# Tail of the final RMSNorm: GpSimd's second output tile moved and split into halves, and the wait chain of the last tile's first half rearranged

A Trainium2 kernel in raw Bass, reviewed for correctness before it was run.

## The reference

~~~python
import jax, jax.numpy as jnp
from jax import lax
import numpy as np
D_MODEL = 1024
BATCH = 1
SEQ = 1024
DEPTH = 1
D_MIX = D_MODEL
D_CONV = D_MIX // 2
N_CONV_HEADS = 8
CONV_WIDTH = 31
D_POOL = D_MIX - D_CONV
POOL_WINDOWS = (2, 4, 8, 16)
N_POOL_GROUPS = len(POOL_WINDOWS)
POOL_GROUP_DIM = D_POOL // N_POOL_GROUPS
D_IN = 2 * D_CONV + D_POOL
D_FF = 2816
FFN_CONV_WIDTH = 3
EPS = 1e-6
kernel_name = "hybrid_conformer_pool_convffn_block"
def _rmsnorm(x, g):
    xf = x.astype(jnp.float32)
    y = xf * lax.rsqrt(jnp.mean(xf * xf, axis=-1, keepdims=True) + EPS)
    return (y * g.astype(jnp.float32)).astype(x.dtype)
def _layernorm(x, g, b):
    xf = x.astype(jnp.float32)
    mu = jnp.mean(xf, axis=-1, keepdims=True)
    xc = xf - mu
    var = jnp.mean(xc * xc, axis=-1, keepdims=True)
    y = xc * lax.rsqrt(var + EPS) * g.astype(jnp.float32) + b.astype(jnp.float32)
    return y.astype(x.dtype)
def _causal_dwconv(x, w, b):
    k, c = w.shape
    y = lax.conv_general_dilated(
        x, w[:, None, :].astype(x.dtype), window_strides=(1,),
        padding=((k - 1, 0),), dimension_numbers=("NWC", "WIO", "NWC"),
        feature_group_count=c)
    return y + b
def _conformer_conv_mixer(a_val, a_gate, conv_w, conv_b, ln_g, ln_b):
    h = a_val * jax.nn.sigmoid(a_gate)
    h = _causal_dwconv(h, conv_w, conv_b)
    h = _layernorm(h, ln_g, ln_b)
    return jax.nn.silu(h)
def _multiscale_pool_mixer(xb, pool_w, pool_scale):
    bsz, s, _ = xb.shape
    xg = xb.reshape(bsz, s, N_POOL_GROUPS, POOL_GROUP_DIM).astype(jnp.float32)
    cs = jnp.cumsum(xg, axis=1)
    pos = jnp.arange(1, s + 1, dtype=jnp.float32)
    outs = []
    for gi, w in enumerate(POOL_WINDOWS):
        c = cs[:, :, gi]
        lag = jnp.pad(c[:, : s - w], ((0, 0), (w, 0), (0, 0)))
        cnt = jnp.minimum(pos, float(w))[None, :, None]
        outs.append((c - lag) / cnt - xg[:, :, gi])
    d = jnp.stack(outs, axis=2).astype(xb.dtype)
    y = jnp.einsum("bsgc,gcd->bsgd", d, pool_w).reshape(bsz, s, D_POOL)
    return y * pool_scale
def setup_inputs(seed: int = 0) -> dict:
    key = jax.random.key(seed)
    ks = jax.random.split(key, 17)
    f32 = jnp.float32
    L = DEPTH
    def nrm(k, shape, scale):
        return jax.random.normal(k, shape, f32) * scale
    return {
        "x": jax.random.normal(ks[0], (BATCH, SEQ, D_MODEL), f32),
        "norm_mix_g": 1.0 + nrm(ks[1], (L, D_MODEL), 0.05),
        "w_in": nrm(ks[2], (L, D_MODEL, D_IN), D_MODEL ** -0.5),
        "conv_a_w": nrm(ks[3], (L, CONV_WIDTH, D_CONV), CONV_WIDTH ** -0.5),
        "conv_a_b": nrm(ks[4], (L, D_CONV), 0.02),
        "ln_a_g": 1.0 + nrm(ks[5], (L, D_CONV), 0.05),
        "ln_a_b": nrm(ks[6], (L, D_CONV), 0.02),
        "pool_w": nrm(ks[7], (L, N_POOL_GROUPS, POOL_GROUP_DIM, POOL_GROUP_DIM), POOL_GROUP_DIM ** -0.5),
        "pool_scale": 1.0 + nrm(ks[8], (L, D_POOL), 0.1),
        "w_out": nrm(ks[9], (L, D_MIX, D_MODEL), D_MIX ** -0.5),
        "norm_ffn_g": 1.0 + nrm(ks[10], (L, D_MODEL), 0.05),
        "w_up": nrm(ks[11], (L, D_MODEL, 2 * D_FF), D_MODEL ** -0.5),
        "conv_f_w": nrm(ks[12], (L, FFN_CONV_WIDTH, D_FF), FFN_CONV_WIDTH ** -0.5),
        "conv_f_b": nrm(ks[13], (L, D_FF), 0.02),
        "w_down": nrm(ks[14], (L, D_FF, D_MODEL), D_FF ** -0.5),
        "norm_final_g": 1.0 + nrm(ks[15], (D_MODEL,), 0.05),
    }
def reference(x, norm_mix_g, w_in, conv_a_w, conv_a_b, ln_a_g, ln_a_b, pool_w,
              pool_scale, w_out, norm_ffn_g, w_up, conv_f_w, conv_f_b, w_down,
              norm_final_g):
    for l in range(DEPTH):
        h = _rmsnorm(x, norm_mix_g[l])
        proj = h @ w_in[l]
        a_val, a_gate, b_in = jnp.split(proj, [D_CONV, 2 * D_CONV], axis=-1)
        ya = _conformer_conv_mixer(a_val, a_gate, conv_a_w[l], conv_a_b[l],
                                   ln_a_g[l], ln_a_b[l])
        yb = _multiscale_pool_mixer(b_in, pool_w[l], pool_scale[l])
        x = x + jnp.concatenate([ya, yb], axis=-1) @ w_out[l]
        h = _rmsnorm(x, norm_ffn_g[l])
        gate, val = jnp.split(h @ w_up[l], 2, axis=-1)
        gate = _causal_dwconv(gate, conv_f_w[l], conv_f_b[l])
        x = x + (jax.nn.silu(gate) * val) @ w_down[l]
    return _rmsnorm(x, norm_final_g)
_drawn_inputs = setup_inputs
def setup_inputs(seed=0):
    import zlib
    import numpy as np
    out = dict(_drawn_inputs(seed))
    spreads = {}
    factors = {'conv_a_b': 3.925, 'ln_a_b': 7.258, 'conv_f_b': 6.64}
    for name, (base, spread) in spreads.items():
        noise = np.random.default_rng([zlib.crc32(name.encode()), seed]).standard_normal(out[name].shape)
        drawn = base * np.exp(spread * noise) if base else spread * noise
        out[name] = __import__('jax').numpy.asarray(drawn.astype(out[name].dtype))
    for name, factor in factors.items():
        out[name] = (out[name] * factor).astype(out[name].dtype)
    return out
~~~

## The kernel before

This version passed the check below.

Parts that the change does not touch are left out, as marked.

~~~python
from contextlib import ExitStack
import concourse.bass as bass
from concourse import mybir
P = 128
BANK = 512
F32 = mybir.dt.float32
F32R = mybir.dt.float32r
ALU = mybir.AluOpType
ACT = mybir.ActivationFunctionType
def hybrid_block(nc, x, norm_mix_g, w_in, conv_a_w, conv_a_b, ln_a_g, ln_a_b, pool_w, pool_scale,
                 w_out, norm_ffn_g, w_up, conv_f_w, conv_f_b, w_down, norm_final_g, out):
    _, SEQ, D = x.shape
    DEPTH, TAPS, D_CONV = conv_a_w.shape
    GROUPS, GDIM = pool_w.shape[1:3]
    D_FF = w_down.shape[1]
    FTAPS = conv_f_w.shape[1]
    WINDOWS = (2, 4, 8, 16)
    EPS = 1e-6
    KT = D // P
    TT = SEQ // P
    HALF = SEQ // 2
    HT = TT // 2
    CT = D_CONV // P
    FT = D_FF // P
    CHUNKS = FT // 2
# ... lines 26 to 39 left out
    CONV_SLOT = 3
    SLOT, J = {}, {}
    SLOTS = {
# ... lines 43 to 51 left out
    PE_ORDER = [
# ... lines 53 to 64 left out
    J_CONST, J_GAIN = J["const",], J["gain",]
    J_T1, J_OUT, J_T2 = ([J[kind, m] for m in range(TT)] for kind in ("t1", "out", "t2"))
    J_IN = [J["in", n] for n in range(2 * CT + GROUPS)]
    J_POOL = [J["pool", n] for n in range(GROUPS)]
    J_LN, J_BACK = ([[J[kind, h, b] for b in range(2)] for h in range(2)] for kind in ("ln", "back"))
    FACTORS = 7
    REST = (T1, T2, T3, T4, B22)
    LAST = CHUNKS - 1
    BLOCKS = [("up", 0, B11), ("up", 1, B11), ("up", 0, B21), ("up", 1, B21)]
# ... lines 74 to 82 left out
    STREAM = [key for i in range(LAST) for key in mixed(i)]
# ... lines 84 to 94 left out
    BLOCK = {key: n for n, key in enumerate(BLOCKS)}
    FIRST_LO = 4
    RING_W = 6
    EARLY = RING_W + 2
# ... lines 99 to 110 left out
    def part_slot(i, p):
        return (2 if p else 1) if i % 2 else (0 if p else 3)
    def down_slot(m):
        return (m + 3) % 4
    def part_count(i, k, p):
        return 14 * i + 2 * k + p + 1
    IN_COLS = (0, D_CONV, W2, D_CONV + W2, 2 * D_CONV + W2, 2 * D_CONV)
    OUT_ROWS = (0, 2, 6, 4)
    U_OUT = len(IN_COLS)
    U_FFN = U_OUT + len(OUT_ROWS)
    W_SLOT = (0, 1, 2, 0, 1, 2, 0, 1, 2, 3)
    POOL_UNITS = 3
    def half_count(q, t):
        return 2 * t + q + 1 if q < 2 else 2 * q + t + 1
    with ExitStack() as ctx:
        def sb(name, shape, dt=F32):
            return ctx.enter_context(nc.sbuf_tensor(name, shape, dt))
        def sem(name):
            return ctx.enter_context(nc.semaphore(name))
        ROWS = TAPS + 4
        BIAS, LN_G, LN_B, SCALE = range(TAPS, ROWS)
        HEAD = (TAPS + 1) * CT
        FROWS = (FTAPS + 1) * FT
        REST_ROWS = FROWS + (ROWS - TAPS - 1) * CT
        RING = 8
        def shared(name, shape, dt):
            with nc.sbuf_tensor(name, shape, dt) as view:
# ... lines 138 to 142 left out
        with ExitStack() as mixer:
            def early(name, shape, dt=F32):
                return mixer.enter_context(nc.sbuf_tensor(name, shape, dt))
# ... lines 146 to 149 left out
            with nc.sbuf_tensor("pw_hi", [P, GROUPS, P], F32R) as pw_hi:
                with nc.sbuf_tensor("pw_lo", [P, GROUPS, P], F32R) as pw_lo:
# ... lines 152 to 169 left out
        with nc.sbuf_tensor("last_hi", [P, SEQ], F32R) as last_hi:
            with nc.sbuf_tensor("unused", [P, SEQ], F32):
                with nc.sbuf_tensor("junk", [P, 2, SEQ], F32) as junk:
# ... lines 173 to 197 left out
        IN, FFN, FINAL, LN = range(4)
# ... lines 199 to 248 left out
        WHOLE = (FT - 2, FT - 1)
# ... lines 250 to 255 left out
        PART_INTO = ((0, 0), (0, 1), (1, 1), (1, 0), (0, 0), (1, 1), (0, 1))
        PART_BEFORE = (4, 6, 5, 3, 0, 2, 1)
        slot = [ctx.enter_context(nc.psum_tensor(f"slot{s}", [P, 2 * BANK], F32)) for s in range(4)]
# ... lines 259 to 340 left out
        first_lo = sem("first_lo")
        factor_done = sem("factor_done")
        p1_copied = sem("p1_copied")
        sum_step = sem("sum_step")
        a22_copied = sem("a22_copied")
        a22_hi_done = sem("a22_hi_done")
        a22_ready = sem("a22_ready")
        s1_sum = sem("s1_sum")
        s1_hi_done = sem("s1_hi_done")
        s1_ready = sem("s1_ready")
        s2_sum = sem("s2_sum")
        s2_hi_done = sem("s2_hi_done")
        s2_ready = sem("s2_ready")
        s3_part = sem("s3_part")
        s3_sum = sem("s3_sum")
        s3_hi_done = sem("s3_hi_done")
        s3_ready = sem("s3_ready")
        s4_part = sem("s4_part")
        s4_sum = sem("s4_sum")
        s4_hi_done = sem("s4_hi_done")
        s4_ready = sem("s4_ready")
        out_ready = sem("out_ready")
        half_sum_done = sem("half_sum_done")
        half_gained = sem("half_gained")
        half_scaled = sem("half_scaled")
        pool_out_ready = sem("pool_out_ready")
        scaled = sem("scaled")
        POOL_TILES = (2, HT)
        def out_count(m):
            return sum(k not in POOL_TILES for k in range(m + 1))
        HI_PIECES = [
            ("t1", 0, 1), ("t1", 0, 0), ("t1", 1, 1), ("t1", 1, 0), ("t1", 2, 0), ("t1", 3, 0), ("t1", 2, 1),
            ("t1", 3, 1), ("t1", 4), ("t1", 5), ("t1", 6), ("t1", 7), ("diff", 0), ("ya", 0, 0), ("ya", 0, 1),
            ("diff", 1), ("yb", 0), ("ya", 0, 2), ("ya", 0, 3), ("yb", 1), ("diff", 2), ("diff", 3), ("yb", 2),
            ("yb", 3), ("t2", 0), ("t2", 1), ("ya", 1, 0), ("ya", 1, 1), ("ya", 1, 2), ("ya", 1, 3), ("t2", 2),
            ("t2", 3)]
        LO_PIECES = [
            ("t1", 1, 0), ("t1", 0, 0), ("t1", 2, 0), ("t1", 3, 0), ("t1", 0, 1), ("t1", 3, 1), ("t1", 1, 1),
            ("t1", 2, 1), ("t1", 4), ("t1", 5), ("t1", 6), ("t1", 7), ("diff", 0), ("ya", 0, 0), ("ya", 0, 1),
            ("diff", 1), ("yb", 0), ("ya", 0, 2), ("ya", 0, 3), ("yb", 1), ("diff", 2), ("diff", 3), ("yb", 2),
            ("yb", 3), ("t2", 0), ("t2", 1), ("ya", 1, 0), ("ya", 1, 1), ("ya", 1, 2), ("ya", 1, 3), ("t2", 2),
            ("t2", 3)]
        HI_DONE = {piece: n + 1 for n, piece in enumerate(HI_PIECES)}
        LO_DONE = {piece: n + 1 for n, piece in enumerate(LO_PIECES)}
        JOINED = {(0, 0): 1, (0, 1): 1, (1, 0): 2, (1, 1): 2, (2, 0): 3, (2, 1): 3, (3, 0): 4, (3, 1): 4}
        LIGHT = {(0, 0): 5, (0, 1): 20, (1, 0): 11, (2, 0): 11, (1, 1): 12, (3, 0): 10, (2, 1): 14, (3, 1): 14}
        FIRST_TAPS = [(0, 0), (0, 1), (1, 0), (1, 1), (2, 0), (2, 1), (3, 0), (3, 1)]
        PRODUCTS = [
            (0, 0, 2, 3), (0, 0, 1, 2), (0, 0, 3, 5), (0, 1, 1, 4), (0, 1, 5, 6), (0, 1, 9, 10), (0, 1, 7, 8),
            (0, 1, 4, 5), (0, 1, 6, 7), (0, 1, 10, 11), (0, 1, 8, 9), (0, 1, 13, 14), (0, 1, 12, 13),
            (0, 1, 11, 12), (0, 1, 15, 17), (1, 0, 2, 3), (1, 0, 1, 2), (0, 1, 14, 15), (0, 1, 17, 18),
            (1, 0, 3, 5), (1, 0, 7, 8), (1, 0, 5, 7), (0, 1, 18, 20), (1, 0, 8, 10), (1, 1, 2, 3), (1, 1, 1, 2),
            (2, 0, 1, 2), (1, 0, 10, 11), (2, 0, 4, 5), (2, 0, 3, 4), (2, 0, 2, 3), (1, 1, 3, 4), (2, 0, 5, 6),
            (2, 0, 7, 8), (2, 1, 1, 2), (2, 0, 8, 9), (2, 0, 6, 7), (1, 1, 5, 7), (2, 0, 10, 11), (1, 1, 4, 5),
            (2, 0, 9, 10), (3, 0, 2, 3), (3, 0, 1, 2), (3, 0, 3, 5), (1, 1, 7, 8), (3, 1, 1, 2), (3, 0, 7, 8),
# ... lines 396 to 399 left out
        ADDS = [
# ... lines 401 to 416 left out
        WINDOW_STEPS = [sum(2 * (k + 1) for k in range(g, GROUPS)) for g in range(GROUPS)]
# ... lines 418 to 452 left out
        def _(sp):
            def load_x(m):
                sp.dma_start(x_sb[:, m, :], x_rows[:, m, :]).then_inc(x_loaded[m], 16)
            def load_gain(src):
                sp.dma_start(gain[:, :], src.broadcast_to([P, D])).then_inc(gain_loaded, 16)
            def load_unit(q):
# ... lines 459 to 464 left out
                else:
                    src = w_out_v[:, OUT_ROWS[q - U_OUT]:OUT_ROWS[q - U_OUT] + 2, :]
                sp.dma_start(whole(raw[:, q % 2, :], q < U_OUT), src).then_inc(raw_loaded[q % 2], 16)
            def load_half(q, t):
                at = IN_COLS[q] + t * P
                sp.dma_start(half_of(raw[:, q, :], True, t), w_in_v[:, :, at:at + P]).then_inc(half_loaded[2 * q + t], 16)
            def load_gate(f):
                if f > 1:
# ... lines 473 to 504 left out
            load_half(1, 1)
            def load_rows(dst, at, src):
                rows = src.rearrange("r (c p) -> (r c) p", p=P)
                n = rows.shape[0]
                sp.dma_start(dst[at:at + n, :], rows).then_inc(consts_loaded, 16)
                return at + n
            load_rows(head_rows, load_rows(head_rows, 0, conv_a_w[0]), conv_a_b)
# ... lines 512 to 517 left out
            sp.wait_ge(pe_done, J_POOL[-1] + 1)
            load_gain(norm_ffn_g)
            sp.wait_ge(lo_done, 2 * (U_FFN - POOL_UNITS) - 2)
            load_up(0)
            sp.wait_ge(lo_done, 2 * (U_FFN - POOL_UNITS))
            load_gate(1)
            load_value(1, 0)
            load_value(1, 1)
            for j in range(CT):
                for h in range(2):
                    sp.wait_ge(conv_done[h], JOINED[j, h])
                load_x(HT + j)
            load_up(2)
            load_down(0, 0)
            load_down(0, 1)
            for i in range(1, LAST):
                load_up(2 * i + 1)
                load_down(i, 0)
                load_down(i, 1)
                load_up(2 * i + 2)
            load_up(FT - 1)
            load_down(LAST, 0)
            load_down(LAST, 1)
            sp.wait_ge(pe_done, J["up", FT - 1, B22] + 1)
            sp.dma_start(final_gain[:, :], norm_final_g.rearrange("(a d) -> a d", a=1).broadcast_to([P, D]))\
              .then_inc(final_gain_loaded, 16)
            for m in range(TT - 2):
                if m in POOL_TILES:
                    sp.wait_ge(pool_out_ready, POOL_TILES.index(m) + 1)
                else:
                    sp.wait_ge(out_ready, out_count(m))
                sp.dma_start(out_rows[:, m, :], raw[:, m % 4 // 2, (m % 2) * D:(m % 2 + 1) * D])\
                  .then_inc(stored[m % 4], 16)
            for c in range(2):
                sp.wait_ge(out_ready, out_count(TT - 3) + 1 + c)
                sp.dma_start(out_rows[:, TT - 2, c * BANK:(c + 1) * BANK],
                             raw[:, 1, c * BANK:(c + 1) * BANK]).then_inc(stored[2], 16)
            for c in range(2):
                if c == 0:
                    sp.wait_ge(half_scaled, 1)
                else:
                    sp.wait_ge(out_ready, out_count(TT - 3) + 3)
                sp.dma_start(out_rows[:, TT - 1, c * BANK:(c + 1) * BANK],
                             raw[:, 1, D + c * BANK:D + (c + 1) * BANK]).then_inc(stored[3], 16)
            for b in range(4):
                sp.wait_ge(stored[b], 16 * (3 if b >= 2 else 2))
        @block.gpsimd
        def _(pool):
            nc.gpsimd.memset(ident[:, :], 0.0).then_inc(ident_ready, 1)
            pool.wait_ge(ident_ready, 1)
            nc.gpsimd.affine_select(out=ident[:, :], in_=ident[:, :], compare_op=ALU.not_equal, fill=1.0,
                                    base=0, pattern=[[-1, P]], channel_multiplier=1).then_inc(ident_ready, 1)
            nc.gpsimd.memset(eps[:, :], EPS).then_inc(small_ready, 1)
            for t in range(WINDOWS[-1]):
                nc.gpsimd.memset(inv_count[:, t:t + 1], 1.0 / (t + 1)).then_inc(small_ready, 1)
            def half_lo(q, t):
                s = W_SLOT[q]
                pool.wait_ge(hi_done, half_count(q, t))
                nc.gpsimd.tensor_tensor(half_of(w_lo[s][:, :], True, t), half_of(raw[:, q % 2, :], True, t),
                                        half_of(w_hi[s][:, :].bitcast(F32), True, t),
                                        ALU.subtract).then_inc(lo_pool_done, 1)
            def window(g, b):
                before = sum(WINDOW_STEPS[k] - (WINDOW_STEPS[k + 1] if k + 1 < GROUPS else 0) for k in range(g + 1, GROUPS))
                if b == 0:
                    pool.wait_ge(tokens_ready, GROUPS - g)
                if g == GROUPS - 1:
                    if b == 0:
                        pool.wait_ge(u_done, CT)
                elif b == (g + 1) % 2:
                    pool.wait_ge(d_step, 3 * (GROUPS - 1 - g))
                w, dst = 2 ** b, tmp[:, b % 2, :]
                src = tmp[:, (b + 1) % 2, :] if b else tokens[:, g, :]
                if before + b:
                    pool.wait_ge(window_step, before + 2 * b)
                nc.gpsimd.tensor_tensor(dst[:, w:SEQ], src[:, w:SEQ], src[:, 0:SEQ - w],
                                        ALU.add).then_inc(window_step, 1)
                nc.gpsimd.tensor_copy(dst[:, 0:w], src[:, 0:w]).then_inc(window_step, 1)
            def add(j, h, s):
                n = product_count[j, h, s]
# ... lines 597 to 652 left out
            def part_factors_12(i):
                pool.wait_ge(down_loaded[0], 16 * (i + 1))
                pool.wait_ge(block_lo, lo_count(BLOCK["part", i, 0]))
                nc.gpsimd.tensor_tensor(part_weights(5), down_raw(1), down_raw(0), ALU.subtract).then_inc(part_factor, 1)
                if i == 0:
                    pool.wait_ge(sum_step, sum_count(1, V0))
                pool.wait_ge(part_factor, 4 * i + 1)
                pool.wait_ge(down_loaded[1], 16 * (i + 1))
                nc.gpsimd.tensor_tensor(part_weights(1), down_raw(3), part_weights(5), ALU.subtract).then_inc(part_factor, 1)
            def part_factors_34(i):
                nc.gpsimd.tensor_tensor(part_weights(2), down_raw(3), down_raw(1), ALU.subtract).then_inc(part_factor, 1)
                pool.wait_ge(block_lo, lo_count(BLOCK["part", i, 1]))
                nc.gpsimd.tensor_tensor(part_weights(3), down_raw(2), part_weights(1), ALU.subtract).then_inc(part_factor, 1)
            half_lo(0, 0)
            half_lo(1, 0)
# ... lines 668 to 783 left out
                low("part", i, 1)
                part_factors_34(i)
                low("up", fu, T4)
                low("part", i, 2)
                low("up", fu, B22)
                low("part", i, 3)
                low("up", fv, B11)
                factor(fv, T1)
                low("part", i, 4)
                low("up", fv, T1)
                factor(fv, T2)
                factor(fv, T3)
                if i < LAST - 1:
                    low("part", i, 5)
                low("up", fv, T2)
                if i < LAST - 1:
                    low("part", i, 6)
                low("up", fv, T3)
                low("up", fv, B21)
                factor(fv, T4)
                low("up", fv, T4)
                low("up", fv, B22)
            low("part", LAST - 1, 5)
            low("part", LAST - 1, 6)
            for b in range(4):
                low("down", LAST, b)
            pool.wait_ge(final_gain_loaded, 16)
            for n, m in enumerate(POOL_TILES):
                at = m % 2 * D
                if m >= HT:
                    pool.wait_ge(stored[m % 4], 16)
                pool.wait_ge(scaled, n + 1)
                nc.gpsimd.tensor_tensor(raw[:, m % 4 // 2, at:at + D], x_sb[:, m, :], final_gain[:, :],
                                        ALU.mult).then_inc(pool_out_ready, 1)
        @block.scalar
        def _(act):
            def norm_std(row, m):
                n = row * TT + m + 1
                if row == IN:
                    act.wait_ge(x_loaded[m], 16)
                act.wait_ge(squares_done, n - 1)
                squares = (prod[:, 2 * (m % 2):2 * (m % 2) + 2, :].rearrange("p a n -> p (a n)") if row == IN
                           else tmp[:, m % 2, :] if row == FFN else junk[:, m % 2, :])
                src = slot[down_slot(m)][:, :] if row == FINAL else x_sb[:, m, :]
                nc.scalar.activation(squares, src, ACT.Square,
                                     accum_out=sumsq[:, row, m:m + 1]).then_inc(squares_done, 1)
                act.wait_ge(squares_done, n)
                nc.scalar.activation(std[:, row, m:m + 1], sumsq[:, row, m:m + 1], ACT.Sqrt,
                                     bias=eps[:, 0:1], scale=1.0 / D).then_inc(std_done, 1)
            def transposed_hi(n, m, rows=slice(0, KT)):
                act.wait_ge(pe_done, n + 1)
                nc.scalar.activation(act_hi[:, rows, m * P:(m + 1) * P],
                                     slot_of(n)[:, :].rearrange("p (k n) -> p k n", k=KT)[:, rows, :],
                                     ACT.Copy).then_inc(act_hi_done, 1)
            def half_hi(q, t):
                s, columns = W_SLOT[q], q < U_OUT
                last_user = {(3, 0): J_IN[0], (3, 1): J_IN[2], (4, 0): J_IN[1], (4, 1): J_IN[3], (5, 0): J_IN[4], (5, 1): J_IN[6]}
                for b in range(2):
                    last_user |= {(6, b): J_IN[7], (7, b): J_IN[9], (8, b): J_IN[2 * CT + 3]}
                if q < 2:
                    act.wait_ge(half_loaded[2 * q + t], 16)
# ... lines 845 to 850 left out
                nc.scalar.activation(half_of(w_hi[s][:, :], columns, t),
                                     half_of(raw[:, q % 2, :], columns, t), ACT.Copy).then_inc(hi_done, 1)
            act.wait_ge(small_ready, 1)
            nc.scalar.activation(warm[:, :], eps[:, :], ACT.Sqrt)
# ... lines 855 to 858 left out
            def consts_out(b):
                consts = slot_of(J_CONST)
                if b == 0:
                    act.wait_ge(pe_done, J_CONST + 1)
                    nc.scalar.activation(chan_head[:, :], consts[:, 0:HEAD], ACT.Copy).then_inc(chan_ready, 1)
                else:
                    nc.scalar.activation(chan_rest[:, :], consts[:, BANK:BANK + REST_ROWS],
                                         ACT.Copy).then_inc(chan_ready, 1)
            def first_sigmoid():
                act.wait_ge(gate_half_done, 2)
# ... lines 869 to 871 left out
            def pool_w_hi():
                act.wait_ge(pool_w_loaded, 16)
                act.wait_ge(normed, TT)
                nc.scalar.activation(pw_hi[:, :, :], pw_raw, ACT.Copy).then_inc(pw_done, 1)
            def gate_sigmoid(j):
                n = J_IN[2 * j + 1]
# ... lines 878 to 882 left out
            def pool_tokens(g):
                n = J_IN[2 * CT + GROUPS - 1 - g]
                act.wait_ge(pe_done, n + 1)
                a = HALF if g == 1 else 0
                nc.scalar.activation(tokens[:, g, a:SEQ], slot_of(n)[:, a:SEQ], ACT.Copy).then_inc(tokens_ready, 1)
            def pool_tokens_half():
                n = J_IN[2 * CT + 2]
# ... lines 890 to 905 left out
            def product(j, h, s):
# ... lines 907 to 917 left out
                nc.scalar.activation(prod[:, (n - 1) % RING, a - h * HALF:HALF], u[:, j, a - s:(h + 1) * HALF - s],
                                     ACT.Copy, scale=chan_col(j, TAPS - 1 - s)).then_inc(product_done, 1)
            def products(j, h, first, end):
                for s in range(first, end):
# ... lines 922 to 929 left out
            def ln_z(h, i):
# ... lines 931 to 933 left out
                nc.scalar.activation(conv[:, h, i, :], slot_of(J_LN[h][i // 2])[:, bank], ACT.Identity,
                                     bias=shift[:, a + i:a + i + 1],
                                     scale=rstd[:, LN, a + i:a + i + 1]).then_inc(z_done, 1)
            def ln_silu(h, j):
                n = J_BACK[h][j // 2]
# ... lines 939 to 943 left out
                nc.scalar.activation(act_hi[:, j, h * HALF:(h + 1) * HALF], y,
                                     ACT.Copy).then_inc(act_hi_done, 1)
            def diff_hi(n):
                g = GROUPS - 1 - n
# ... lines 948 to 951 left out
                act.wait_ge(d_step, 3 * (n + 1))
                nc.scalar.activation(act_hi[:, CT + g, :], tokens[:, g, :], ACT.Copy).then_inc(act_hi_done, 1)
            def pool_output(n):
                g = GROUPS - 1 - n
                act.wait_ge(pe_done, J_POOL[n] + 1)
                nc.scalar.activation(act_hi[:, CT + g, :], slot_of(J_POOL[n])[:, :], ACT.Copy,
                                     scale=chan_col(g, SCALE)).then_inc(act_hi_done, 1)
            def block_high(*key):
                n = BLOCK[key]
# ... lines 961 to 985 left out
                else:
                    act.wait_ge(pe_done, block_used(block_before(n)))
                nc.scalar.activation(block_at(n, 0), block_raw(n), ACT.Copy).then_inc(block_hi, 1)
            def a22_high(m):
                q, cols, pair = tile_of(m)
# ... lines 991 to 995 left out
            def s1_high(m):
                q, cols, pair = tile_of(m)
                act.wait_ge(s1_sum, q + 1)
                nc.scalar.activation(act_hi[:, 0:HT, cols], act_lo_f[:, 0:HT, cols], ACT.Copy).then_inc(s1_hi_done, 1)
            def s2_high(m):
                q, cols, pair = tile_of(m)
                act.wait_ge(s2_sum, q + 1)
                nc.scalar.activation(sums[:, q, S2, 0], sums_f[:, q, S2, 1], ACT.Copy).then_inc(s2_hi_done, 1)
            def s3_high(m):
                q, cols, pair = tile_of(m)
                act.wait_ge(s3_sum, q + 1)
                nc.scalar.activation(sums[:, q, S3, 0], sums_f[:, q, S3, 1], ACT.Copy).then_inc(s3_hi_done, 1)
            def s4_high(m):
                q, cols, pair = tile_of(m)
                act.wait_ge(s4_sum, q + 1)
                nc.scalar.activation(sums[:, q, S4, 0], sums_f[:, q, S4, 1], ACT.Copy).then_inc(s4_hi_done, 1)
            def t2_std(m):
                act.wait_ge(x1_done, m + 1)
# ... lines 1014 to 1016 left out
            def p1_copy(f):
                act.wait_ge(pe_done, J["up", f, B11] + 1)
                if f >= 2:
                    g = 0 if f == 2 else f - 1
                    act.wait_ge(sum_step, sum_count(g, V0))
                nc.scalar.activation(u2_buf(f), slot[gate_slot(f)][:, 0:BANK], ACT.Copy).then_inc(p1_copied, 1)
            def last_tap(f):
                act.wait_ge(pe_done, J["up", f, B21] + 1)
# ... lines 1025 to 1035 left out
            def gv_high(f):
                act.wait_ge(gated, f + 1)
                if f == FT - 2:
                    act.wait_ge(pe_done, J["up", FT - 1, B22] + 1)
                nc.scalar.activation(gv_bufs(f)[0], gv_bufs(f)[2], ACT.Copy).then_inc(gv_hi_done, 1)
            def a11_high(i):
                act.wait_ge(gated, 2 * i + 1)
                if i:
                    act.wait_ge(pe_done, J["part", i - 1, 0, 1] + 1)
                nc.scalar.activation(a11_hi[:, :], even_f[:, 0:HALF], ACT.Copy).then_inc(a11_hi_done, 1)
            def d3_high(i):
                act.wait_ge(d3_sum, i + 1)
                nc.scalar.activation(s34_hi[:, 0, :], s34_f[:, 0, :], ACT.Copy).then_inc(d3_hi_done, 1)
            def odd_high(i):
                act.wait_ge(gated, 2 * i + 2)
                nc.scalar.activation(odd_hi[:, :], odd_f[:, :], ACT.Copy).then_inc(odd_hi_done, 1)
            def d12_high(i):
                act.wait_ge(d2_sum, i + 1)
                if i == 0:
                    act.wait_ge(pe_done, J["up", 2, B11] + 1)
                nc.scalar.activation(s12_hi[:, :, :], s12_f[:, :, :], ACT.Copy).then_inc(d12_hi_done, 1)
            def d4_high(i):
                act.wait_ge(d4_sum, i + 1)
                nc.scalar.activation(s34_hi[:, 1, :], s34_f[:, 1, :], ACT.Copy).then_inc(d4_hi_done, 1)
            def high(f, k):
                block_high("up", f, k)
# ... lines 1062 to 1313 left out
                    a11_high(i + 1)
                    d3_high(i + 1)
                    high_run(i, 17, 18)
                    p1_copy(fv)
                    high_run(i, 18, 21)
                    high_run(i + 1, 0, 2)
                    last_tap(fv)
                    high_run(i + 1, 2, 6)
                else:
                    high_run(i, 17, 18)
                    p1_copy(fv)
                    high_run(i, 18, 21)
                    down_high(LAST, 0)
                    down_high(LAST, 1)
                    last_tap(fv)
                    down_high(LAST, 2)
                    gv_high(fu)
                    down_high(LAST, 3)
                    silu(fv)
                    gv_high(fv)
            nc.scalar.activation(warm_end[:, :], eps[:, :], ACT.Sqrt)
            act.wait_ge(gv_lo_done, len(WHOLE))
            for m in range(TT - 1):
                act.wait_ge(x2_done, m + 1)
                norm_std(FINAL, m)
                if m in POOL_TILES:
                    act.wait_ge(rstd_done, 2 * TT + m + 1)
                    nc.scalar.activation(x_sb[:, m, :], slot[down_slot(m)][:, :], ACT.Copy,
                                         scale=rstd[:, FINAL, m:m + 1]).then_inc(scaled, 1)
            def half_squares(c, total):
                if c == 0:
                    act.wait_ge(half_gained, 1)
                else:
                    act.wait_ge(x2_done, TT + c)
                act.wait_ge(squares_done, 3 * TT - 1 + c)
                cols = slice(c * BANK, (c + 1) * BANK)
                nc.scalar.activation(junk[:, 1, cols], slot[down_slot(TT - 1)][:, cols], ACT.Square, accum_out=total).then_inc(squares_done, 1)
            first_sum, first_mean = sumsq[:, IN, 0:1], std[:, IN, 0:1]
            half_squares(0, first_sum)
            act.wait_ge(squares_done, 3 * TT)
            nc.scalar.activation(first_mean, first_sum, ACT.Identity, bias=eps[:, 0:1], scale=1.0 / D)\
              .then_inc(half_sum_done, 1)
            half_squares(1, sumsq[:, FINAL, TT - 1:TT])
            act.wait_ge(squares_done, 3 * TT + 1)
            act.wait_ge(half_sum_done, 1)
            nc.scalar.activation(std[:, FINAL, TT - 1:TT], sumsq[:, FINAL, TT - 1:TT], ACT.Sqrt,
                                 bias=first_mean, scale=1.0 / D).then_inc(std_done, 1)
            act.wait_ge(rstd_done, 3 * TT)
            nc.scalar.activation(raw[:, 1, D:D + BANK], raw[:, 1, D:D + BANK], ACT.Copy,
                                 scale=rstd[:, FINAL, TT - 1:TT]).then_inc(half_scaled, 1)
        @block.vector
        def _(dve):
            def norm_apply(row, m):
                n = row * TT + m + 1
                if row == IN and m >= 2:
                    dve.wait_ge(pe_done, J_T1[m - 2] + 1)
                dve.wait_ge(std_done, n)
                nc.vector.reciprocal(rstd[:, row, m:m + 1], std[:, row, m:m + 1]).then_inc(rstd_done, 1)
                dve.wait_ge(rstd_done, n)
                if row == FINAL:
                    dve.wait_ge(final_gain_loaded, 16)
                elif row == FFN:
                    dve.wait_ge(gain_loaded, 16)
                else:
                    dve.wait_ge(gain_made, 1)
                if row == FINAL:
                    if m >= 4:
                        dve.wait_ge(stored[m % 4], 16)
                    dst, done = raw[:, m % 4 // 2, (m % 2) * D:(m % 2 + 1) * D], out_ready
                else:
                    dst, done = tmp[:, m % 2, :], normed
                g = final_gain if row == FINAL else gain
                src = slot[down_slot(m)][:, :] if row == FINAL else x_sb[:, m, :]
                nc.vector.scalar_tensor_tensor(dst, src, rstd[:, row, m:m + 1], g[:, :],
                                               ALU.mult, ALU.mult).then_inc(done, 1)
            def gain_out():
                dve.wait_ge(pe_done, J_GAIN + 1)
                nc.vector.tensor_copy(gain[:, :].rearrange("p (q c) -> p c q", c=KT),
                                      slot_of(J_GAIN)[:, :].rearrange("p (c q) -> p c q", c=KT)).then_inc(gain_made, 1)
            def transposed_lo(n, m, count, rows=slice(0, KT)):
                dve.wait_ge(act_hi_done, count)
                cols = slice(m * P, (m + 1) * P)
# ... lines 1396 to 1449 left out
            def make_u(j, half=None):
# ... lines 1451 to 1454 left out
                nc.vector.tensor_tensor(u[:, j, a:e], slot_of(J_IN[2 * j])[:, a:e], tmp[:, j % 2, a:e],
                                        ALU.mult).then_inc(u_half_done if half == 0 else u_done, 1)
            def pool_difference(g):
                n = GROUPS - 1 - g
# ... lines 1459 to 1463 left out
                nc.vector.tensor_tensor(edge[:, 0:w - 1], sums[:, 0:w - 1], inv_count[:, 0:w - 1],
                                        ALU.mult).then_inc(d_step, 1)
                nc.vector.scalar_tensor_tensor(tokens[:, g, w - 1:SEQ], sums[:, w - 1:SEQ], 1.0 / w,
                                               tokens[:, g, w - 1:SEQ], ALU.mult, ALU.subtract)\
# ... lines 1468 to 1481 left out
            def ln_shift(h, b):
                a, n = h * HT + 2 * b, 2 * h + b + 1
                dve.wait_ge(ln_std_done, n)
                nc.vector.reciprocal(rstd[:, LN, a:a + 2], std[:, LN, a:a + 2]).then_inc(ln_rstd_done, 1)
                dve.wait_ge(ln_rstd_done, n)
                for i in range(a, a + 2):
                    nc.vector.tensor_scalar(shift[:, i:i + 1], mean_var[:, i, 0:1], rstd[:, LN, i:i + 1], -1.0,
                                            ALU.mult, ALU.mult).then_inc(ln_shift_done, 1)
            def ya_lo(h, j):
                cols = slice(h * HALF, (h + 1) * HALF)
# ... lines 1492 to 1509 left out
            def yb_lo(n):
                g = GROUPS - 1 - n
                dve.wait_ge(act_hi_done, HI_DONE["yb", n])
                nc.vector.scalar_tensor_tensor(act_lo[:, CT + g, :], slot_of(J_POOL[n])[:, :],
                                               chan_col(g, SCALE), act_hi[:, CT + g, :].bitcast(F32),
                                               ALU.mult, ALU.subtract).then_inc(act_lo_done, 1)
            def s3_begin(m):
                q, cols, pair = tile_of(m)
# ... lines 1518 to 1587 left out
            def gate(f):
                t, ps = gv_bufs(f)[2], slot[gate_slot(f)]
                dve.wait_ge(last_tap_done, f + 1)
                for s in (1, 2):
                    if s == 2:
                        dve.wait_ge(gate_one, f + 1)
                    nc.vector.scalar_tensor_tensor(t[:, s:SEQ], ps[:, 0:SEQ - s],
                                                   fchan_col(f, FTAPS - 1 - s), t[:, s:SEQ],
                                                   ALU.mult, ALU.add).then_inc(gate_one if s == 1 else gate_taps, 1)
            def gate_times_value(f):
                t = gv_bufs(f)[2]
                dve.wait_ge(gate_silu, f + 1)
                dve.wait_ge(sum_step, sum_count(f, V0))
                nc.vector.tensor_tensor(t, t, slot[value_slot(f)][:, :], ALU.mult).then_inc(gated, 1)
            def gv_low(f):
                hi, lo, t = gv_bufs(f)
                dve.wait_ge(gv_hi_done, WHOLE.index(f) + 1)
                nc.vector.tensor_tensor(lo, t, hi.bitcast(F32), ALU.subtract).then_inc(gv_lo_done, 1)
            def d3_make(i):
# ... lines 1607 to 1648 left out
            def add_down(m):
                dve.wait_ge(pe_done, J["down", LAST, m] + 1)
                dve.wait_ge(part_added, part_count(LAST - 1, 6, 1))
                ps = slot[down_slot(m)][:, :]
                nc.vector.tensor_tensor(ps, x_sb[:, m, :], ps, ALU.add).then_inc(x2_done, 1)
            def add_pair(i, k, p):
                h, c = PART_INTO[k]
# ... lines 1656 to 1941 left out
            def add_half(c):
# ... lines 1943 to 1945 left out
                ps = slot[down_slot(TT - 1)][:, cols]
                nc.vector.tensor_tensor(ps, x_sb[:, TT - 1, cols], ps, ALU.add).then_inc(x2_done, 1)
            def final_scale(m):
                dve.wait_ge(std_done, 2 * TT + m + 1)
                nc.vector.reciprocal(rstd[:, FINAL, m:m + 1], std[:, FINAL, m:m + 1]).then_inc(rstd_done, 1)
            def gain_first_half():
                dve.wait_ge(x2_done, TT)
                dve.wait_ge(stored[3], 16)
                nc.vector.tensor_tensor(raw[:, 1, D:D + BANK], slot[down_slot(TT - 1)][:, 0:BANK], final_gain[:, 0:BANK],
# ... lines 1955 to 1984 left out
        def _(pe):
# ... lines 1986 to 2091 left out
            LAST_TILE = (7, 7)
# ... lines 2093 to 2375 left out
_INS = ["x", "norm_mix_g", "w_in", "conv_a_w", "conv_a_b", "ln_a_g", "ln_a_b", "pool_w", "pool_scale",
        "w_out", "norm_ffn_g", "w_up", "conv_f_w", "conv_f_b", "w_down", "norm_final_g"]
def kernel(**inputs):
# ... lines 2379 to 2384 left out
    for name in _INS:
        a = np.ascontiguousarray(inputs[name])
        arrays[f"in_{name}"] = a
        args.append(nc.dram_tensor(f"in_{name}", a.shape, mybir.dt.from_np(a.dtype), kind="ExternalInput").ap())
    out = nc.dram_tensor("out_0", inputs["x"].shape, F32, kind="ExternalOutput").ap()
# ... lines 2390 to 2393 left out
~~~

## The change

The final normalisation shares output tiles between VectorE and GpSimd. The change moves GpSimd's second tile from 4 to 5 and handles it as two 512-column parts, so that ScalarE's scaling, GpSimd's gain multiply and the store can overlap. For the last tile, ScalarE starts the sum of squares of the first half as soon as the residual add has produced it. The wait for VectorE's gain product moves down to the in-place scaling that consumes it.

~~~diff
--- before.py
+++ after.py
@@ -364,9 +364,11 @@
         half_gained = sem("half_gained")
         half_scaled = sem("half_scaled")
         pool_out_ready = sem("pool_out_ready")
         scaled = sem("scaled")
-        POOL_TILES = (2, HT)
+        POOL_TILES = (2, TT - 3)
+        def pool_parts(m):
+            return (slice(0, D),) if m < HT else (slice(0, BANK), slice(BANK, D))
         def out_count(m):
             return sum(k not in POOL_TILES for k in range(m + 1))
         HI_PIECES = [
             ("t1", 0, 1), ("t1", 0, 0), ("t1", 1, 1), ("t1", 1, 0), ("t1", 2, 0), ("t1", 3, 0), ("t1", 2, 1),
@@ -541,10 +543,16 @@
             sp.wait_ge(pe_done, J["up", FT - 1, B22] + 1)
             sp.dma_start(final_gain[:, :], norm_final_g.rearrange("(a d) -> a d", a=1).broadcast_to([P, D]))\
               .then_inc(final_gain_loaded, 16)
             for m in range(TT - 2):
+                if m == POOL_TILES[1]:
+                    for c, cols in enumerate(pool_parts(m)):
+                        sp.wait_ge(pool_out_ready, 2 + c)
+                        sp.dma_start(out_rows[:, m, cols], raw[:, m % 4 // 2, (m % 2) * D + c * BANK:(m % 2) * D + (c + 1) * BANK])\
+                          .then_inc(stored[m % 4], 16)
+                    continue
                 if m in POOL_TILES:
-                    sp.wait_ge(pool_out_ready, POOL_TILES.index(m) + 1)
+                    sp.wait_ge(pool_out_ready, 1)
                 else:
                     sp.wait_ge(out_ready, out_count(m))
                 sp.dma_start(out_rows[:, m, :], raw[:, m % 4 // 2, (m % 2) * D:(m % 2 + 1) * D])\
                   .then_inc(stored[m % 4], 16)
@@ -559,9 +567,9 @@
                     sp.wait_ge(out_ready, out_count(TT - 3) + 3)
                 sp.dma_start(out_rows[:, TT - 1, c * BANK:(c + 1) * BANK],
                              raw[:, 1, D + c * BANK:D + (c + 1) * BANK]).then_inc(stored[3], 16)
             for b in range(4):
-                sp.wait_ge(stored[b], 16 * (3 if b >= 2 else 2))
+                sp.wait_ge(stored[b], 16 * (3 if b >= 1 else 2))
         @block.gpsimd
         def _(pool):
             nc.gpsimd.memset(ident[:, :], 0.0).then_inc(ident_ready, 1)
             pool.wait_ge(ident_ready, 1)
@@ -807,15 +815,18 @@
             low("part", LAST - 1, 6)
             for b in range(4):
                 low("down", LAST, b)
             pool.wait_ge(final_gain_loaded, 16)
-            for n, m in enumerate(POOL_TILES):
+            parts_done = 0
+            for m in POOL_TILES:
                 at = m % 2 * D
                 if m >= HT:
                     pool.wait_ge(stored[m % 4], 16)
-                pool.wait_ge(scaled, n + 1)
-                nc.gpsimd.tensor_tensor(raw[:, m % 4 // 2, at:at + D], x_sb[:, m, :], final_gain[:, :],
-                                        ALU.mult).then_inc(pool_out_ready, 1)
+                for cols in pool_parts(m):
+                    parts_done += 1
+                    pool.wait_ge(scaled, parts_done)
+                    nc.gpsimd.tensor_tensor(raw[:, m % 4 // 2, at + cols.start:at + cols.stop], x_sb[:, m, cols],
+                                            final_gain[:, cols], ALU.mult).then_inc(pool_out_ready, 1)
         @block.scalar
         def _(act):
             def norm_std(row, m):
                 n = row * TT + m + 1
@@ -1337,15 +1348,13 @@
                 act.wait_ge(x2_done, m + 1)
                 norm_std(FINAL, m)
                 if m in POOL_TILES:
                     act.wait_ge(rstd_done, 2 * TT + m + 1)
-                    nc.scalar.activation(x_sb[:, m, :], slot[down_slot(m)][:, :], ACT.Copy,
-                                         scale=rstd[:, FINAL, m:m + 1]).then_inc(scaled, 1)
+                    for cols in pool_parts(m):
+                        nc.scalar.activation(x_sb[:, m, cols], slot[down_slot(m)][:, cols], ACT.Copy,
+                                             scale=rstd[:, FINAL, m:m + 1]).then_inc(scaled, 1)
             def half_squares(c, total):
-                if c == 0:
-                    act.wait_ge(half_gained, 1)
-                else:
-                    act.wait_ge(x2_done, TT + c)
+                act.wait_ge(x2_done, TT + c)
                 act.wait_ge(squares_done, 3 * TT - 1 + c)
                 cols = slice(c * BANK, (c + 1) * BANK)
                 nc.scalar.activation(junk[:, 1, cols], slot[down_slot(TT - 1)][:, cols], ACT.Square, accum_out=total).then_inc(squares_done, 1)
             first_sum, first_mean = sumsq[:, IN, 0:1], std[:, IN, 0:1]
@@ -1357,8 +1366,9 @@
             act.wait_ge(squares_done, 3 * TT + 1)
             act.wait_ge(half_sum_done, 1)
             nc.scalar.activation(std[:, FINAL, TT - 1:TT], sumsq[:, FINAL, TT - 1:TT], ACT.Sqrt,
                                  bias=first_mean, scale=1.0 / D).then_inc(std_done, 1)
+            act.wait_ge(half_gained, 1)
             act.wait_ge(rstd_done, 3 * TT)
             nc.scalar.activation(raw[:, 1, D:D + BANK], raw[:, 1, D:D + BANK], ACT.Copy,
                                  scale=rstd[:, FINAL, TT - 1:TT]).then_inc(half_scaled, 1)
         @block.vector
~~~

## The check

The check is the build for the chip, then a run in the instruction-level simulator with its race detector on. The run must end, and the outputs must be finite and agree with the reference within bounds. The ways it can end:

A. it passes
B. a data race: two accesses to the same memory (SBUF, PSUM or DRAM) that nothing orders, a PSUM bank conflict among them
C. a semaphore race: a wait that different increments can meet, or an increment or clear that is not ordered with a wait and can change what the wait sees
D. deadlock or hang: instructions wait on each other for ever, whether the build finds the cycle, the simulator stops, or the run times out
E. NaN or inf turns up in an output or on the way
F. wrong values: finite, but they differ from the reference by more than the check allows
G. a read of memory that was never written or still holds another tile's data, or an access out of bounds
H. the build refuses the kernel: no space, an operand or instruction that the hardware rules do not allow, or a check of the builder such as low-precision accumulation
I. the chip stops the program with an error

## The review, before the run

Numbers: TT = 8, HT = 4, D = 1024, BANK = 512. `POOL_TILES` goes from (2, 4) to (2, 5). `down_slot` gives tile 5 slot 0, tile 6 slot 1 and tile 7 slot 2.

**Counts, checked and safe**
- `scaled`: tile 2 gives 1, and tile 5 gives 2 and 3. GpSimd waits `parts_done` = 1, 2, 3, which matches.
- `pool_out_ready`: 1, then 2 and 3. SP waits 1, then `2 + c`. Each store reads only the half just written.
- `out_count`: tiles 0, 1, 3, 4 give 1, 2, 3, 4. `out_count(TT - 3)` is 4 before and after, so the later waits at 5, 6 and 7 still fit.
- `stored[1]`: 16 for tile 1, then two DMAs for tile 5, making 48. The final wait is now 3×16 for b ≥ 1 and 2×16 for b = 0, which matches. The 16 that GpSimd awaits can come only from tile 1, because tile 5's stores follow GpSimd's own writes.

**Buffers, checked and safe**
- `raw[:, 0, D:2D]` is rewritten for tile 5 only after `stored[1]` reaches 16. Tile 4 now goes through `norm_apply`, which waits `stored[0]`.
- `x_sb[:, 5]` is read by `add_down(5)` before `x2_done` reaches 6. ScalarE overwrites it later, and GpSimd reads the half already scaled.
- Slot 0 has no later down tile after tile 5. The counts for tiles 0 to 3, which free slots for tiles 4 to 7, do not move.
- `junk[:, 1]` is ordered by `squares_done` ≥ 23. The in-place scale of `raw[:, 1, D:D + BANK]` is still ordered after its VectorE writer by the moved `act.wait_ge(half_gained, 1)`.
- The hidden VectorE tail must choose `final_scale` or `norm_apply` through `POOL_TILES`. That cannot be seen, but it is the natural form. ScalarE's wait for `rstd_done` 22 then needs only `final_scale(5)`.
- Shapes, slices and numerics are unchanged apart from the split.

**Least trusted: bank 0 of slot 2**

`x2_done` is 7 after `add_down(6)`, 8 after `add_half(0)` and 9 after `add_half(1)`. At 8, two instructions become eligible:
- VectorE, in `gain_first_half`: `dve.wait_ge(x2_done, TT)`, then a read of `slot[down_slot(TT - 1)][:, 0:BANK]`.
- ScalarE, in `half_squares(0)`: now `act.wait_ge(x2_done, TT + c)`, then a read of `slot[down_slot(TT - 1)][:, cols]` with cols 0:512.

Both read the same 2 KiB bank on all 128 partitions.

The old `act.wait_ge(half_gained, 1)` made ScalarE read after VectorE. The new one comes after both half squares and the square root, so it orders only the access to `raw`.

The remaining waits do not replace it. `gain_first_half` waits only for `x2_done` and `stored[3]`. VectorE cannot wait on this square earlier in its stream, because in the old version the square itself waited for the gain and such an order would have deadlocked. ScalarE's other waits here are `squares_done` 23 and, earlier, `rstd_done` 22. The latter would help only if `final_scale(5)` were queued behind the last tile's gain, which is unlikely.

The two reads do not corrupt each other as ordinary data. However, the Trainium skill's "PSUM — Partial Sum Buffer" page says that two engines on one bank and quadrant collide even when both only read, and that the chip raises an error instead of arbitrating. The old special case for c == 0 is what an author writes to keep those reads apart. The other visible shared reads are also chained: `norm_apply` reads a slot after `std_done`, and `yb_lo` after `act_hi_done`.

`half_squares(1)` against `add_half(1)` is ordered by `x2_done` 9. Bank 1 activity during the first square is a different bank.

The main uncertainty is whether the race detector reports an unordered pair of reads as a bank conflict. The second is the unseen VectorE tail.

A 0.32, B 0.58, C 0.02, D 0.04, E 0.005, F 0.015, G 0.005, H 0.005, I 0.01

Forecast: B

## The result

The version failed with a data race.

~~~text
PsumBankConflict: PSUM bank conflict (core 0): Activation READ(slot2) and the earlier DVE READ(slot2) both use PSUM bank 4, partitions 0-31, and nothing orders them: the earlier instruction is DVE instruction #754 and engine Activation is only synchronized with DVE instructions through #753. Two engines may not access one 2048-byte PSUM bank within the same 32-partition quadrant at the same time, reads included and whether or not their bytes overlap (here partitions 0-127 on DVE and 0-127 on Activation): the bank is one single-ported RAM per partition and the hardware does not arbitrate. On trn2 the NEFF runs to completion and NRT reports TRAINIUM_NC_ERROR_TYPE_PSUM_COLLISION (NRT_EXEC_COMPLETED_WITH_ERR, code 1004), a colliding read can return corrupted data and a colliding Activation or DVE write is mostly dropped; measured for every pairing of a PE write, an Activation read or write and a DVE read or write in one block, clean across quadrants and across banks. Order the two with a semaphore wait, or put them on different banks. (neuron-cc's scheduler fences such pairs, in a pass concourse does not run; Tile serializes the accesses to each PSUM bank.)
Prior Instruction I-4930 : DVE TensorTensor wait:S[stored3]>=16 out=[dt.float32@raw_set+3072:[[4096, 128], [1, 512]]] in=[dt.float32@slot2_set:[[1024, 128], [1, 512]], dt.float32@final_gain_set:[[1024, 128], [1, 512]]] op=AluOpType.mult  update:S[half_gained]++1
Current Instruction I-3044 : ACT Activation wait:S[squares_done]>=23 out=[dt.float32@junk_set+1024:[[2048, 128], [1, 512]], dt.float32@sumsq_set:[[24, 128], [1, 1]]] in=[dt.float32@slot2_set:[[1024, 128], [1, 512]], 0, 1, 0] func=ActivationFunctionType.Square  update:S[squares_done]++1
~~~

## The repair

A later version passed the same check. Against the failing version:

~~~diff
--- before.py
+++ after.py
@@ -1347,33 +1347,35 @@
             for m in range(TT - 1):
                 act.wait_ge(x2_done, m + 1)
                 norm_std(FINAL, m)
                 if m in POOL_TILES:
                     act.wait_ge(rstd_done, 2 * TT + m + 1)
                     for cols in pool_parts(m):
                         nc.scalar.activation(x_sb[:, m, cols], slot[down_slot(m)][:, cols], ACT.Copy,
                                              scale=rstd[:, FINAL, m:m + 1]).then_inc(scaled, 1)
             def half_squares(c, total):
-                act.wait_ge(x2_done, TT + c)
+                if c == 0:
+                    act.wait_ge(half_gained, 1)
+                else:
+                    act.wait_ge(x2_done, TT + c)
                 act.wait_ge(squares_done, 3 * TT - 1 + c)
                 cols = slice(c * BANK, (c + 1) * BANK)
                 nc.scalar.activation(junk[:, 1, cols], slot[down_slot(TT - 1)][:, cols], ACT.Square, accum_out=total).then_inc(squares_done, 1)
             first_sum, first_mean = sumsq[:, IN, 0:1], std[:, IN, 0:1]
             half_squares(0, first_sum)
             act.wait_ge(squares_done, 3 * TT)
             nc.scalar.activation(first_mean, first_sum, ACT.Identity, bias=eps[:, 0:1], scale=1.0 / D)\
               .then_inc(half_sum_done, 1)
             half_squares(1, sumsq[:, FINAL, TT - 1:TT])
             act.wait_ge(squares_done, 3 * TT + 1)
             act.wait_ge(half_sum_done, 1)
             nc.scalar.activation(std[:, FINAL, TT - 1:TT], sumsq[:, FINAL, TT - 1:TT], ACT.Sqrt,
                                  bias=first_mean, scale=1.0 / D).then_inc(std_done, 1)
-            act.wait_ge(half_gained, 1)
             act.wait_ge(rstd_done, 3 * TT)
             nc.scalar.activation(raw[:, 1, D:D + BANK], raw[:, 1, D:D + BANK], ACT.Copy,
                                  scale=rstd[:, FINAL, TT - 1:TT]).then_inc(half_scaled, 1)
         @block.vector
         def _(dve):
             def norm_apply(row, m):
                 n = row * TT + m + 1
                 if row == IN and m >= 2:
                     dve.wait_ge(pe_done, J_T1[m - 2] + 1)
~~~

## Which parts matter

Each of these was run through the same check:

- only the part of the repair at lines 1356 to 1356 (from `act.wait_ge(x2_done, TT + c)`) of the failing version: passed the check
- only the part of the repair at lines 1370 to 1370 (from `act.wait_ge(half_gained, 1)`) of the failing version: failed with a data race, as before

## Why

**The fault.** In the failing version, ScalarE's first half square is released by the wrong event. `half_squares(c, total)` now begins with `act.wait_ge(x2_done, TT + c)`. With TT = 8 and c = 0 it waits for 8, the value reached when `add_half(0)` has written the first half of tile 7's residual sum.

The `x2_done` wait at the head of `gain_first_half` on VectorE is `dve.wait_ge(x2_done, TT)`, also 8. It waits for `stored[3]` too, then reads `slot[down_slot(TT - 1)][:, 0:BANK]`. `down_slot(7)` is (7 + 3) % 4 = 2, so both instructions read columns 0 to 511 of slot 2.

Each slot is `[P, 2 * BANK]` of fp32, two banks. Columns 0 to 511 of slot 2 are one bank, the bank 4 of the message. Both engines use partitions 0 to 127, so every quadrant is shared.

Nothing orders the two reads:
- The other wait in `half_squares` before the square is `act.wait_ge(squares_done, 3 * TT - 1 + c)`, 23 for c = 0. That is ScalarE's own count, and it is the wait printed on I-3044.
- The old version had `act.wait_ge(half_gained, 1)` ahead of this square. `half_gained` is the increment on VectorE's gain product, I-4930.
- The failing version moves that wait below the square root, where it orders only the in-place scaling of `raw[:, 1, D:D + BANK]`.

The tool says the same. The gain product is DVE instruction #754, and ScalarE is synchronised with VectorE only through #753.

Two of the old wait's jobs matter here. It ordered ScalarE's later write of `raw` after the gain product, and it kept ScalarE out of bank 4 while VectorE read it. Moving it kept the first job and dropped the second. No value flows between the two reads, so the data dependence alone does not show that second job.

**The repair.** The part that puts the branch back at line 1356 passed alone. For c == 0 ScalarE again waits for `half_gained`, so its read starts after VectorE's read has completed. `x2_done` 8 still holds by then, because `gain_first_half` waited for it first. For c = 1 the wait stays at `x2_done` 9. This is a real ordering of the two accesses, so it cures the fault and does not merely quiet the checker.

The other part, removing the moved `act.wait_ge(half_gained, 1)` at line 1370, failed alone with the same data race. It is tidying: with the wait back ahead of the square, the later one is redundant.

The rest of the change stayed in the version that passed: the move of `POOL_TILES` to (2, 5), the split by `pool_parts`, the counts of `scaled`, `pool_out_ready` and `stored`, and the new stores. It has nothing to do with the failure.

**Not settled.** The message does not name instruction #753. `add_half(0)`, whose increment ScalarE last awaits from VectorE, fits it, but the order of VectorE's closing instructions is not printed. Putting the gain product behind the square, with VectorE waiting on ScalarE, might also order the pair; that was not run.

## On a chip

Yes, whenever the two reads overlap in time. The Trainium skill's page "PSUM — Partial Sum Buffer" reports that a ScalarE read and a VectorE read of one bank and quadrant raise a collision error, end the run with status 1004 and mostly return wrong data; the tool message names the same error and says that a colliding read can return corrupted data. How often they would overlap in this kernel is not shown, since VectorE's read also waits for `stored[3]`.

## The review in hindsight

The forecast was B, and the review named the right pair of instructions and the right bank. The deciding step was to ask what the moved wait had ordered besides `raw`: "The old `act.wait_ge(half_gained, 1)` made ScalarE read after VectorE. The new one comes after both half squares and the square root, so it orders only the access to `raw`." It then went through `squares_done` 23 and `rstd_done` 22, and judged it unlikely that the latter replaces it, since the VectorE tail was not printed. It also ruled out a hidden opposite order from the fact that the unchanged VectorE stream, with such an order, would have deadlocked in the old version.

One sentence is loose: "The two reads do not corrupt each other as ordinary data." The page it cites says that colliding reads mostly get wrong data. The review also held back for "whether the race detector reports an unordered pair of reads as a bank conflict", and the run shows that it does.

## What to carry to other kernels

When a wait moves down to the instruction that consumes its data, list every access between the old and the new place and ask which of them the wait also kept apart. In PSUM this includes two reads: VectorE and ScalarE may not be in one bank and quadrant together, so a VectorE and a ScalarE read of one bank and quadrant that are released by the same semaphore value need an order between themselves. A special case such as `c == 0` that waits on another reader and not on the producer may be that order.
